# A change to a kernel

A Trainium2 kernel in raw Bass. Each change is traced through the code before it is run; then its result is given, and at the end why.

## The inputs

From the reference program:

~~~python
D_MODEL = 1024
BATCH = 1
SEQ = 512
DEPTH = 2
GRID_W = 64
CTX_LEN = 256
N_MIXERS = 3
N_CONV_LAYERS = (DEPTH + N_MIXERS - 1) // N_MIXERS
N_ATTN_LAYERS = (DEPTH + N_MIXERS - 2) // N_MIXERS
N_LRU_LAYERS = DEPTH // N_MIXERS
N_MOD = 6
EPS = 1e-6
CONV_WIDTH = 31
HEAD_DIM = 64
N_HEADS = D_MODEL // HEAD_DIM
N_KV_HEADS = 4
GQA_GROUP = N_HEADS // N_KV_HEADS
Q_DIM = N_HEADS * HEAD_DIM
KV_DIM = N_KV_HEADS * HEAD_DIM
WINDOW = 128
ATTN_BLOCK = 128
ROPE_BASE = 10000.0
ROPE_PAIRS = HEAD_DIM // 4
D_RNN = D_MODEL
LRU_BLOCKS = 8
LRU_BLOCK_DIM = D_RNN // LRU_BLOCKS
LRU_CONV_W = 4
LRU_C = 8.0
N_EXPERTS = 16
N_GROUPS = 4
EXPERTS_PER_GROUP = N_EXPERTS // N_GROUPS
TOP_K = 2
D_EXPERT = 512
MOE_BLOCK = 128
kernel_name = 'hybrid_conv_swa_rglru_moe_dit'
~~~

The reference program's inputs, by name, type and shape:

~~~text
x: float32 [1, 512, 1024]
c: float32 [1, 1024]
ctx: float32 [1, 256, 1024]
c_ctx: float32 [1024]
w_mod: float32 [2, 1024, 6144]
b_mod: float32 [2, 6144]
norm_mix: float32 [2, 1024]
norm_ffn: float32 [2, 1024]
norm_f: float32 [1024]
conv_pw1: float32 [1, 1024, 2048]
conv_pw1_b: float32 [1, 2048]
conv_dw: float32 [1, 31, 1024]
conv_dw_b: float32 [1, 1024]
conv_ln_g: float32 [1, 1024]
conv_ln_b: float32 [1, 1024]
conv_pw2: float32 [1, 1024, 1024]
conv_pw2_b: float32 [1, 1024]
attn_w_qkv: float32 [1, 1024, 1536]
attn_w_o: float32 [1, 1024, 1024]
attn_sink: float32 [1, 16]
lru_w_in: float32 [0, 1024, 2048]
lru_conv_w: float32 [0, 2, 4, 1024]
lru_conv_b: float32 [0, 2, 1024]
lru_wa: float32 [0, 2, 8, 128, 128]
lru_ba: float32 [0, 2, 1024]
lru_wx: float32 [0, 2, 8, 128, 128]
lru_bx: float32 [0, 2, 1024]
lru_lam: float32 [0, 2, 1024]
lru_w_out: float32 [0, 1024, 1024]
moe_w_router: float32 [1024, 16]
moe_router_bias: float32 [16]
moe_w1: float32 [2, 16, 1024, 512]
moe_w3: float32 [2, 16, 1024, 512]
moe_w2: float32 [2, 16, 512, 1024]
~~~

## The kernel

This version passes the check below. Parts that the changes do not touch are left out, as marked.

~~~python
from contextlib import ExitStack
import numpy as np
import concourse.bass as bass
from concourse import mybir
ALU = mybir.AluOpType
ACT = mybir.ActivationFunctionType
AX = mybir.AxisListType
F32 = mybir.dt.float32
F32R = mybir.dt.float32r
I32 = mybir.dt.int32
U32 = mybir.dt.uint32
P = 128
D = 1024
KT = D // P
SEQ = 512
CTX = 256
CT = CTX // P
LT = SEQ // P
TILES = CT + LT
TOK = TILES * P
# ... lines 21 to 29 left out
DH = 64
NKV = 4
GQ = NH // NKV
NE = 16
NG = 4
FE = 512
MAXB = [TILES * 2 + NE, LT * 2 + NE]
# ... lines 37 to 42 left out
for _n, _w in (("ident", P), ("tri", P), ("pick", 2), ("pick_e", NE), ("tokid", TILES), ("rev4", NG), ("rev16", NE),
               ("iota", P),
               ("thr", TILES), ("mask_mid", 5 * P), ("mask_first", 4 * P), ("cos", LT * DH), ("sin", LT * DH)):
    if _n == "mask_mid":
        EARLY_W = _at
    CW[_n] = (_at, _w)
    _at += _w
CONSTS_W = _at
# ... lines 51 to 82 left out
    def __init__(self, eng, sem, n=0):
        self.eng, self.sem, self.n = eng, sem, n
# ... lines 85 to 88 left out
def build(nc, a, out):
    with ExitStack() as stack:
        def sb(name, shape, dt=F32):
            return stack.enter_context(nc.sbuf_tensor(name, shape, dt))
        def sem(name):
            return stack.enter_context(nc.semaphore(name))
# ... lines 95 to 98 left out
        ones = sb("ones", [P, P])
# ... lines 100 to 109 left out
        spare = sb("spare", [P, 1])
# ... lines 111 to 118 left out
        with ExitStack() as place:
            def shared(name, shape, dt=F32):
                return place.enter_context(nc.sbuf_tensor(name, shape, dt))
            HT = shared("HT", [P, KT, TOK])
            RING = shared("RING", [P, 6, 4096])
            ROWS = shared("ROWS", [P, 6, D])
            AR = shared("AR", [P, 8192])
        with ExitStack() as place:
# ... lines 127 to 140 left out
            XG = shared("XG", [P, D])
            YO = shared("YO", [P, D])
# ... lines 143 to 145 left out
        PS = stack.enter_context(nc.psum_tensor("PS", [P, 8, 512], F32))
        vrow = ROWS[:, 0, 0:4 * P].rearrange("p (a n) -> p a n", a=4)
        PSF = PS[:, :, :].rearrange("p b n -> p (b n)")
        HTF = HT[:, :, :].rearrange("p k n -> p (k n)")
# ... lines 150 to 174 left out
        rowsd = [dram(f"rows_of_layer{L}", [2 * NMOD, D]) for L in range(2)]
        h2d = [dram(f"moe_in{L}", [TOK, D]) for L in range(2)]
        yd = [dram(f"moe_out{L}", [MAXB[L] * P, D]) for L in range(2)]
        def const(name, parts=P):
            at, w = CW[name]
            if at >= EARLY_W:
                return AR[:, 3 * D + at - EARLY_W:3 * D + at - EARLY_W + w]
            return CN[0:parts, at:at + w]
        ident = const("ident")
# ... lines 184 to 191 left out
        def ar(at, shape):
            n = int(np.prod(shape))
            v = AR[:, at:at + n]
# ... lines 195 to 199 left out
        def slot(i, k):
            return RING[:, i, :].rearrange("p (k n) -> p k n", k=k)
        def bc(ap, shape):
            return ap.to_broadcast([P] + list(shape))
        def stream(t):
            return 0 if t < CT else 1
# ... lines 206 to 219 left out
        mod_summed = [sem(f"mod_summed{L}") for L in range(2)]
        mod_cols = [sem(f"mod_cols{L}") for L in range(2)]
# ... lines 222 to 229 stand in the diff
        xn_ready = [sem("xn_ready")] * 2
        xn_turned = [sem("xn_turned")] * 2
        hA_ready = [sem("hA_ready")] * 2
        hB_ready = [sem("hB_ready")] * 2
        before_mixer = [sq_done[0], ms_ready[0], rms_ready[0], xn_ready[0], xn_turned[0], hA_ready[0], hB_ready[0]]
# ... lines 235 to 250 left out
        brow_in = sem("brow_in")
        again = []
# ... lines 253 to 258 stand in the diff
        wr_scaled = both("wr_scaled")
        shift_summed = both("shift_summed")
# ... lines 261 to 308 left out
        w_lo = both("w_lo")
        w2_hi = both("w2_hi")
        w2_lo = both("w2_lo")
        y_out = both("y_out")
        nil_set = both("nil_set")
        nil_out = both("nil_out")
# ... lines 315 to 321 stand in the diff
        roped = sem("roped")
        q_turned = sem("q_turned")
        qA_ready = sem("qA_ready")
        qB_ready = sem("qB_ready")
        k_ready = sem("k_ready")
        v_ready = sem("v_ready")
# ... lines 328 to 345 left out
        def mod_sum(L, at, w=1):
            return PS[:, 7, bass.ds(at * 2 + L * 2 * MCOLS, 2 * w)]
        PARTS = ROWS[:, 0:3, :].rearrange("p a n -> p (a n)")[:, 0:2560].rearrange("p (c n) -> p c n", c=5)
        MODT = ROWS[0:2 * MCOLS, 2, 512:512 + 2 * P].rearrange("p (l n) -> p l n", l=2)
        def mod_rows_sum(pe, bank, w):
            for k in range(KT):
                g = 32 * (k % 4)
                ins = pe.matmul(PS[g:g + 32, bank, :], sc2[:, k, :], w[:, k, :], start=(k < 4), stop=(k >= 4),
# ... lines 354 to 360 left out
        def mod_columns(dve, L, v0, v1):
            st = Steps(dve, dve_step, dve_n[0])
            c0, c1 = v0 * KT, v1 * KT
            pm = mod_sum(L, c0, c1 - c0).rearrange("p (m s) -> p m s", s=2)
            for s in range(2):
                st(nc.vector.tensor_tensor(modc[:, L, s, c0:c1], pm[:, :, s],
                                           cols[:, BM + L * MCOLS + c0:BM + L * MCOLS + c1], ALU.add))
# ... lines 368 to 376 left out
        def mod_rows_turn(pe, L):
            pe.wait_ge(mod_cols[L], 2 - L)
            pe.transpose(PS[0:2 * MCOLS, 4 + L, 0:P], modc[:, L, :, :].rearrange("p s m -> p (s m)"),
                         ident).then_inc(mod_turned, 1)
# ... lines 381 to 385 left out
            eng.dma_start(rowsd[L].rearrange("v (k p) -> (v k) p", p=P), MODT[:, L, :]).then_inc(rows_out, 16)
        def load_row(eng, L, s, v, where, done):
# ... lines 388 to 404 stand in the diff
        def turned_dve(dve, L, u, raw=False):
            s = stream(u)
# ... lines 407 to 418 stand in the diff
        def norm_act(act, L, first_wait, raw=False):
            st = Steps(act, act_step, act_n[0])
# ... lines 421 to 426 left out
            nc.scalar.activation(rstd[:, :], ss[:, :], ACT.Sqrt).then_inc(rms_ready[L], 1)
            for t in range(TILES):
                turned_act(act, L, t, raw)
            act_n[0] = st.n
        def norm_dve(dve, L, raw=False):
            st = Steps(dve, dve_step, dve_n[0])
            dve.wait_ge(sq_done[L], TILES)
            nc.vector.tensor_scalar(ss[:, :], ss[:, :], 1.0 / D, EPS, ALU.mult, ALU.add).then_inc(ms_ready[L], 1)
            dve.wait_ge(rms_ready[L], 1)
            st(nc.vector.reciprocal(rstd[:, :], rstd[:, :]))
            for t in range(TILES + 1):
# ... lines 438 to 440 left out
                    nc.vector.tensor_scalar(XN[:, t % 2, :], X[:, t, :], rstd[:, t:t + 1], None,
                                            ALU.mult).then_inc(xn_ready[L], 1)
# ... lines 443 to 458 stand in the diff
            pw = a["conv_pw1"][0].rearrange("(k p) n -> p k n", p=P)
            for j in js:
                for u in range(2):
                    at = i * 2 * P + (j * P + (1 - u) * D)
                    sp.dma_start(PWB[:, j, u, :, :], pw[:, :, bass.ds(at, P)]).then_inc(pw_in[j], 16)
        with nc.Block() as block:
            @block.sync
            def _(sp):
                sp.dma_start(CN[:, :], a["consts"][:, 0:EARLY_W]).then_inc(par_in, 16)
                for L in range(2):
                    sp.dma_start(vrow[L * MCOLS:(L + 1) * MCOLS, 0, :],
                                 a["b_mod"][L].rearrange("(r q) -> r q", q=P)).then_inc(par_in, 16)
                at = 0
                for n, w in VECS:
                    src = a[n]
                    src = src.rearrange("(r q) -> r q", q=P) if len(src.shape) == 1 else \
                        src.rearrange("l (r q) -> (l r) q", q=P)
                    sp.dma_start(vrow[at:at + w, 1, :], src).then_inc(par_in, 16)
                    at += w
                dw = a["conv_dw"][0].rearrange("t (r q) -> (t r) q", q=P)
                for i in range(2):
                    n = TAPS * KT // 2
                    sp.dma_start(vrow[0:n, 2 + i, :], dw[i * n:(i + 1) * n, :]).then_inc(par_in, 16)
                wm = a["w_mod"][0].rearrange("(k p) n -> p k n", p=P)
                for c in range(4):
                    sp.dma_start(slot(1 + c, KT), wm[:, :, c * 512:(c + 1) * 512]).then_inc(modA_in[c], 16)
                load_pw(sp, 0)
            @block.scalar
            def _(act):
                act.dma_start(X[:, 0:CT, :], a["ctx"][0].rearrange("(t p) d -> p t d", p=P)).then_inc(x_in, 16)
                act.dma_start(X[:, CT:TILES, :], a["x"][0].rearrange("(t p) d -> p t d", p=P)).then_inc(x_in, 16)
                act.dma_start(WRT[:, :, :], a["moe_w_router"].rearrange("(k p) e -> p k e", p=P)).then_inc(par_in, 16)
                act.dma_start(rbias[:, :], a["moe_router_bias"].partition_broadcast(P)).then_inc(par_in, 16)
                act.dma_start(sinkb[:, :], a["attn_sink"][0].partition_broadcast(P)).then_inc(par_in, 16)
                act.wait_ge(par_cols, 2)
                nc.scalar.activation(sgc[:, :], cols[:, VC["c"]:VC["c"] + 2 * KT], ACT.Sigmoid).then_inc(sg_done, 1)
                norm_act(act, 0, lambda e, t: e.wait_ge(x_in, 32) if t == 0 else None, raw=True)
                for c in range(4):
                    act.wait_ge(part_summed, c + 1)
                    nc.scalar.activation(PARTS[:, c, :], PS[:, MOD_BANKS[c], :], ACT.Copy).then_inc(part_copied, 1)
                act.wait_ge(hA_ready[0], TILES)
                act.wait_ge(mod_cols[0], 1)
                for k in range(KT // 2):
                    for s, (t0, t1) in enumerate(((0, CTX), (CTX, TOK))):
                        nc.scalar.activation(HT[:, k, t0:t1], HT[:, k, t0:t1], ACT.Identity,
                                             scale=modc[:, 0, s, KT + k:KT + k + 1], bias=modc[:, 0, s, k:k + 1])
            @block.gpsimd
            def _(pool):
                pool.memset(ones[:, :], 1.0).then_inc(ones_set, 1)
            n_par = 1 + 2 + len(VECS) + 2 + 3
            @block.tensor
            def _(pe):
                pe.wait_ge(par_in, 16 * n_par)
                n = TAPS * KT // 2
                pe.transpose(PS[:, 0, 0:2 * MCOLS], vrow[0:2 * MCOLS, 0, :], CN[0:2 * MCOLS, 0:2 * MCOLS])
                pe.transpose(PS[:, 0, 96:184], vrow[0:88, 1, :], CN[0:88, 0:88])
                for i in range(2):
                    ins = pe.transpose(PS[:, 0, 184 + i * n:184 + (i + 1) * n], vrow[0:n, 2 + i, :], CN[0:n, 0:n])
                ins.then_inc(par_turned, 1)
                pe.wait_ge(sc_ready, 1)
                def add(c):
                    pe.wait_ge(part_copied, c + 1)
                    mod_rows_add(pe, 0, 4 * c, c)
                pe.wait_ge(modA_in[0], 16)
                mod_rows_sum(pe, MOD_BANKS[0], slot(1, KT))
                norm_pe(pe, 0)
                for c in range(1, 4):
                    pe.wait_ge(modA_in[c], 16)
                    if c == 3:
                        pe.wait_ge(part_copied, 1)
                    mod_rows_sum(pe, MOD_BANKS[c], slot(1 + c, KT))
                    add(c - 1)
                add(3)
                pe.wait_ge(part_turned, 4)
                pe.sem_inc(part_turned, 1)
                pe.sem_inc(mod_summed[0], 1)
            @block.vector
            def _(dve):
                nc.vector.memset(sc2[:, :, :], 0.0).then_inc(par_cols, 1)
                dve.wait_ge(par_turned, 1)
                nc.vector.tensor_copy(cols[:, :], PS[:, 0, 0:184 + TAPS * KT]).then_inc(par_cols, 1)
                dve.wait_ge(par_cols, 2)
                dve.wait_ge(sg_done, 1)
                for s, n in ((1, "c"), (0, "c_ctx")):
                    at = VC[n] - VC["c"]
                    ins = nc.vector.tensor_tensor(sc2[:, :, s], cols[:, VC[n]:VC[n] + KT], sgc[:, at:at + KT], ALU.mult)
                ins.then_inc(sc_ready, 1)
                norm_dve(dve, 0, raw=True)
                dve.wait_ge(mod_summed[0], 1)
                mod_columns(dve, 0, 0, 2)
                dve.wait_ge(mod_cols[0], 1)
                dve.wait_ge(hB_ready[0], TILES)
                for k in range(KT // 2, KT):
                    for s, (t0, t1) in enumerate(((0, CTX), (CTX, TOK))):
                        nc.vector.tensor_scalar(HT[:, k, t0:t1], HT[:, k, t0:t1], modc[:, 0, s, KT + k:KT + k + 1],
                                                modc[:, 0, s, k:k + 1], ALU.mult, ALU.add)
# ... lines 555 to 565 left out
        def split_hi(act, L, load, q):
            for p in range(2):
                act.wait_ge((w1_in, w3_in, w2_in)[q][p], load * 16 + 16)
                nc.scalar.activation(part(W_HI[q], p), part(WRAW[q], p), ACT.Copy).then_inc(
# ... lines 570 to 576 left out
        def load_weights(sp, L, e, qs):
            for q in qs:
                src = a[("moe_w1", "moe_w3", "moe_w2")[q]][L].rearrange("e (k p) f -> e p k f", p=P)
                if e:
                    sp.wait_ge((w2_lo if q == 2 else w_lo)[L], e * 2 if q == 2 else e * 4 + (q * 2 - 2))
                kn = FE // P if q == 2 else KT
                for p in range(2):
                    half = slice(p * kn // 2, (p + 1) * kn // 2)
                    sp.dma_start(part(WRAW[q], p).rearrange("p (k f) -> p k f", k=kn // 2),
                                 src[e][:, half, :]).then_inc((w1_in, w3_in, w2_in)[q][p], 16)
        def gather(pool, L):
            src = h2d[L][:, :] if L == 0 else h2d[L][0:SEQ, :]
# ... lines 589 to 604 left out
        def project_and_route(block, L, lhs, weights, bias, tiles, lhs_wait):
# ... lines 606 to 616 left out
            def _(sp):
                sp.wait_ge(rows_out, 32)
                if L == 0:
                    sp.wait_ge(scaled, KT)
                for s in streams:
                    for v, w in zip((2, 4, 3), row[s]):
                        load_row(sp, L, s, v, w, rows_in[L])
                load_weights(sp, L, 0, (0, 1))
                sp.wait_ge(nil_set[L], 1)
                for b in range(NE, nb):
                    sp.dma_start(yd[L][b * P:(b + 1) * P, :].rearrange("p (a n) -> p a n", a=4),
                                 NIL.unsqueeze(1).to_broadcast([P, 4, 256])).then_inc(nil_out[L], 16)
                for i in range(NT):
                    sp.wait_ge(h2_ready[L], i + 1)
                    sp.dma_start(h2d[L][i * P:(i + 1) * P, :], H2[:, i % 2, :]).then_inc(h2_out[L][i % 2], 16)
                for b in range(2):
                    sp.wait_ge(h2_out[L][b], 16 * (NT // 2))
                sp.wait_ge(logits_part[L], NT)
                sp.wait_ge(nil_out[L], 16 * (nb - NE))
                load_weights(sp, L, 0, (2,))
            @block.tensor
            def _(pe):
# ... lines 639 to 664 left out
                def rank(u):
                    pe.wait_ge(chosen[L], u + 1)
                    pe.matmul(RANK, tri, SELM[:, u, :], start=True, stop=False)
                    pe.matmul(RANK, ones[:, :], CUM[:, u, :], start=False, stop=True).then_inc(ranked[L], 1)
# ... lines 669 to 724 left out
                pe.matmul(COUNT, ones[:, :], CUM[:, NT, :], start=True, stop=True).then_inc(counted[L], 1)
# ... lines 726 to 733 left out
            def _(act):
# ... lines 735 to 744 left out
                for i in range(NT):
# ... lines 746 to 751 left out
                    nc.scalar.activation(XTB[:, i % 2, 0:4, :], PS[:, 4, :].rearrange("p (k n) -> p k n", k=4),
                                         ACT.Copy).then_inc(xA_copied[L], 1)
                    square(i, 1)
                    act.wait_ge(f_ms[L], i + 1)
                    nc.scalar.activation(rstd[:, t:t + 1], ss[:, t:t + 1], ACT.Sqrt).then_inc(f_rms[L], 1)
# ... lines 757 to 760 left out
                    nc.scalar.activation(LOGT[:, i % 2, :], PS[:, 6, 0:P], ACT.Copy).then_inc(logits_copied[L], 1)
# ... lines 762 to 776 left out
            def _(pool):
                G_ = nc.gpsimd
                for u in range(NT - 1):
                    pool.wait_ge(dests_ready[L], u + 1)
                    pick(pool, G_, u, lane_set, 4 * u, picks_early)
                pool.wait_ge(idx_ready[L], 1)
                pool.tensor_copy(icur[:, :], IDX[:, 0:1]).then_inc(idx_first[L], 1)
                pool.wait_ge(idx_first[L], 1)
                for b in range(2):
                    pool.wait_ge(h2_out[L][b], 16 * (NT // 2))
                gather(pool, L)
            @block.vector
            def _(dve):
# ... lines 790 to 864 left out
                def shift_h2(i):
                    h2 = H2[:, i % 2, :]
                    V_.tensor_tensor(h2, h2, ROWS[:, row[stream(tiles[i])][2], :], ALU.add).then_inc(h2_ready[L], 1)
# ... lines 868 to 870 left out
                dve.wait_ge(rows_in[L], 16 * 3 * len(streams))
# ... lines 872 to 957 left out
        with nc.Block() as block:
            @block.sync
            def _(sp):
                wm = [a["w_mod"][L].rearrange("(k p) n -> p k n", p=P) for L in range(2)]
                for one in before_mixer:
                    sp.sem_clear(one)
# ... lines 964 to 1024 left out
            def _(act):
                def copy_part(i, c):
                    act.wait_ge(part_summed, i * 5 + (5 + c))
                    act.wait_ge(part_turned, i * 5 + (1 + c))
                    nc.scalar.activation(PARTS[:, c, :], PS[:, 6, :], ACT.Copy).then_inc(part_copied, 1)
# ... lines 1030 to 1048 left out
                nc.scalar.activation(STD, STD, ACT.Sqrt).then_inc(std_ready, 1)
# ... lines 1050 to 1055 left out
            def _(dve):
                nc.vector.memset(UP[:, :, :], 0.0).then_inc(conv_step, 1)
                for one in glu_done + [conv_done]:
                    dve.sem_inc(one, 1)
                with dve.Fori(0, KT // 2) as i:
                    base = dve.snap(i * NSTEP + 1)
                    n = 0
                    for j in range(2):
# ... lines 1064 to 1075 left out
                        for k in range(TAPS):
# ... lines 1077 to 1084 left out
                            elif k == 1:
# ... lines 1086 to 1097 left out
                for f in range(KT):
                    nc.vector.scalar_tensor_tensor(out=V[:, f, :], in0=MEAN, scalar=-1.0 / D, in1=V[:, f, :],
# ... lines 1100 to 1104 left out
                nc.vector.tensor_scalar(STD, VAR, 1.0 / D, EPS, ALU.mult, ALU.add).then_inc(var_ready, 1)
# ... lines 1106 to 1112 left out
            def lhs0(i, k):
                at = i * P if i < CT else LAT0 + (i - CT) * P
                return V[:, k, at:at + P]
            def wait0(pe, k):
                if k == 0:
                    pe.wait_ge(w_in[0], 32)
# ... lines 1119 to 1124 stand in the diff
                return eng.value_load(INFO[0:1, N_BLOCKS:N_BLOCKS + 1], min_val=NE, max_val=nb)
            def last_block(eng):
# ... lines 1127 to 1131 left out
            with nc.Block() as block:
                @block.sync
                def _(sp):
                    n = blocks(sp)
                    load_weights(sp, L, 1, (0, 1))
                    for e in range(2, NE):
# ... lines 1138 to 1148 stand in the diff
                def _(pool):
                    n = blocks(pool)
                    with pool.Fori(1, n + 1) as b:
                        place = place_of(pool, b)
                        pool.wait_ge(xg_in[L], b * 16)
                        pool.wait_ge(xg_turned[L], b)
                        pool.wait_ge(info_ready[L], 1)
                        pool.tensor_copy(icur[:, :], IDX[:, bass.ds(place, 1)]).then_inc(idx_set[L], 1)
                        pool.wait_ge(info_ready[L], 1)
                        pool.wait_ge(idx_set[L], b)
                        gather(pool, L)
                    pool.wait_ge(xg_in[L], n * 16 + 16)
                @block.tensor
                def _(pe):
                    n = blocks(pe)
                    def turn_x(b):
                        pe.wait_ge(xg_in[L], b * 16 + 16)
                        for k in range(KT):
                            ins = pe.transpose(PS[:, 3 + k // 4, (k % 4) * P:(k % 4 + 1) * P],
                                               XG[:, k * P:(k + 1) * P], ident)
# ... lines 1169 to 1173 left out
                    def up(load, q, bank, done):
                        for k in range(KT):
                            if k % 4 == 0:
                                pe.wait_ge(w_lo[L], split_count(q, load) + (k // 4 - 1))
                            ins = product(bank, XHI[:, k, :], XLO[:, k, :], q, k * FE, k == 0, k == KT - 1)
                        ins.then_inc(done[L], 1)
                    def turn_hid(b):
                        pe.wait_ge(hid_ready[L], b + 1)
                        for k in range(FE // P):
                            ins = pe.transpose(PHB[:, k * P:(k + 1) * P], HID[:, k * P:(k + 1) * P], ident)
                        ins.then_inc(hid_turned[L], 1)
                    def down(b, load):
                        pe.wait_ge(w2_lo[L], split_count(2, load))
# ... lines 1187 to 1189 left out
                        for c in range(2):
                            for k in range(FE // P):
                                ins = product(PS[:, 5 + c, :], HHI[:, k, :], HLO[:, k, :], 2, k * D + c * 512,
# ... lines 1193 to 1215 left out
                def _(act):
# ... lines 1217 to 1225 left out
                    def x_hi(b):
# ... lines 1227 to 1229 left out
                        nc.scalar.activation(XHI[:, :, :],
                                             PS[:, 3:5, :].rearrange("p a (k n) -> p (a k) n", k=4),
                                             ACT.Copy).then_inc(xTa[L], 1)
# ... lines 1233 to 1237 left out
                    def hid_hi(b):
                        act.wait_ge(hid_turned[L], b + 1)
                        nc.scalar.activation(HHI[:, :, :], PHB.rearrange("p (k n) -> p k n", k=4),
                                             ACT.Copy).then_inc(hT_ready[L], 1)
                    def y_store(b, rows):
# ... lines 1243 to 1245 left out
                        nc.scalar.activation(YO[:, :].rearrange("p (a n) -> p a n", a=2), PS[:, 5:7, :],
                                             ACT.Copy).then_inc(ya_ready[L], 1)
                        act.wait_ge(ya_ready[L], b + 1)
                        act.dma_start(yd[L][rows, :], YO[:, :]).then_inc(y_out[L], 16)
                    x_hi(0)
                    silu(0)
                    def block_step(b, rows):
# ... lines 1253 to 1256 left out
                        if rows is not None:
# ... lines 1258 to 1334 left out
                    hid_lo(last)
        combine_norm = [(sq_done[1], ms_ready[1], rms_ready[1]), (f_sq[1], f_ms[1], f_rms[1])]
# ... lines 1337 to 1353 stand in the diff
                    act.wait_ge(x_done[L], i)
                    if i >= 2:
                        act.wait_ge(sq, 2 * base + i - 1)
                    nc.scalar.activation(JUNK, X[:, t, :], ACT.Square, accum_out=ss[:, t:t + 1]).then_inc(sq, 1)
                    act.wait_ge(combine_norm[L][1], base + i)
                    nc.scalar.activation(rstd[:, t:t + 1], ss[:, t:t + 1], ACT.Sqrt).then_inc(rms, 1)
                if i >= 2:
                    after(i - 2)
        def combine_dve(dve, L, tiles, base, after, last):
            sq, ms, rms = combine_norm[L]
# ... lines 1364 to 1370 stand in the diff
                    st(nc.vector.scalar_tensor_tensor(out=c1, in0=c2, scalar=GATE[:, 1, i:i + 1], in1=c1,
                                                      op0=ALU.mult, op1=ALU.add))
                if 1 <= i <= len(tiles):
                    t = tiles[i - 1]
                    dve.wait_ge(sq, 2 * base + i)
# ... lines 1376 to 1382 stand in the diff
                    dve.wait_ge(rms, base + i)
                    st(nc.vector.reciprocal(rstd[:, t:t + 1], rstd[:, t:t + 1]))
# ... lines 1385 to 1389 left out
        QT = RING[:, 3, :].rearrange("p (r n) -> p r n", r=8)
        KTT = ar(0, [2, TOK])
        VT = ar(2 * TOK, [TILES, NKV * DH])
# ... lines 1393 to 1399 stand in the diff
        sink_of, neg_sink = (AR[:, 5 * D + 3 * HEADS + i * NH:5 * D + 3 * HEADS + (i + 1) * NH] for i in range(2))
# ... lines 1401 to 1413 stand in the diff
                    if u >= 2:
                        dve.wait_ge(xn_turned[1], u - 1)
# ... lines 1416 to 1487 stand in the diff
                                            sinkb[:, :].rearrange("p (x b r) -> p x r b", x=2, b=2), by, None,
                                            ALU.mult).then_inc(sinks_placed, 1)
                dve.wait_ge(tables_in, 16)
                def copies(u):
                    dve.wait_ge(q_turned, u + 1)
                    if u >= CT:
                        j = u - CT
                        nc.vector.tensor_copy(QT[:, 4:8, j * P:(j + 1) * P],
                                              PS[:, 4, :].rearrange("p (k n) -> p k n", k=4)).then_inc(qB_ready, 1)
                    nc.vector.tensor_copy(KTT[:, :, u * P:(u + 1) * P],
                                          PS[:, 5, 0:2 * P].rearrange("p (k n) -> p k n", k=2)).then_inc(k_ready, 1)
# ... lines 1499 to 1505 stand in the diff
                        continue
                    j = t - CT
# ... lines 1508 to 1518 left out
                    for p2 in range(2):
                        s0 = p2 * 512
                        to = RO[:, s0:s0 + 512].rearrange("p (r b n) -> p b r n", r=GQ, b=2)
                        i1, i2 = (z[:, s0:s0 + 512].rearrange("p (b r n) -> p b r n", b=2, r=GQ) for z in (RT1, RT2))
                        st(nc.vector.tensor_tensor(to, i1, i2, ALU.add))
                    nc.vector.tensor_tensor(RO[:, D:D + 256], RT1[:, D:D + 256], RT2[:, D:D + 256],
                                            ALU.add).then_inc(roped, 1)
                    copies(t)
                dve_n[0] = st.n
        SS = HT[:, :, :].rearrange("p k n -> p (k n)")[:, 0:6 * 640].rearrange("p (b n) -> p b n", b=6)
        PT = RING[:, 2, 0:4 * 640].rearrange("p (b n) -> p b n", b=4)
        OT = RING[:, 0, :].rearrange("p (j k n) -> p j k n", j=LT, k=KT)
        WO = [slot(4, 4), slot(5, 4)]
        STEPS_A = LT * PAIRS_Q
        def span(j):
            return [0, 1] + [CT + m for m in range(max(j - 1, 0), min(j + 2, LT))]
# ... lines 1535 to 1537 left out
        def spread_at(s):
            j, p = s // PAIRS_Q - 1, s % PAIRS_Q
            return [(j, p - 2)] if 0 <= j < LT - 1 and 2 <= p < 6 else []
        SPREAD = [x for s in range(STEPS_A) for x in spread_at(s)]
        assert len(SPREAD) == 4 * (LT - 1)
        WIDE = RING[:, 1, :].rearrange("p (j k n) -> p j k n", j=LT, k=KT)
# ... lines 1544 to 1549 stand in the diff
                        sp.dma_start(WO[x][b * DH:(b + 1) * DH, :, :], wo[x, b]).then_inc(w_in[1], 16)
            @block.tensor
            def _(pe):
                for s in range(STEPS_A + 3):
                    if s < STEPS_A:
# ... lines 1555 to 1558 left out
                        for c0, c1 in ((0, 2), (2, 4), (4, 5)):
                            if c0 >= len(tl):
                                continue
                            for b in range(2):
                                h = b * DH
                                ins = pe.matmul(PSF[:, 1024 * b + c0 * P:1024 * b + c1 * P],
                                                QT[h:h + DH, x * GQ + r, j * P:(j + 1) * P],
                                                KTT[h:h + DH, x, tl[c0] * P:(tl[c0] + c1 - c0) * P],
                                                start=True, stop=True)
                                if c1 == len(tl):
                                    ins.then_inc(scored, 1)
                    u = s - 2
                    if 0 <= u < STEPS_A:
# ... lines 1572 to 1576 left out
                        for b in range(2):
                            for c in range(4):
                                ins = pe.transpose(PS[:, 4 + b, c * P:(c + 1) * P],
                                                   SS[:, 2 * (u % 3) + b, c * P:(c + 1) * P], ident)
                        if n == 5:
                            if spread_at(s - 1):
                                pe.wait_ge(o_normed, SPREAD.index(spread_at(s - 1)[0]) + 1)
                            for b in range(2):
                                ins = pe.transpose(PS[:, 6, b * P:(b + 1) * P], SS[:, 2 * (u % 3) + b, 512:640], ident)
                        ins.then_inc(p_turned, 1)
                    if s == STEPS_A + 2:
                        pe.wait_ge(inv_wide, LT)
                        for k in range(KT):
                            ins = pe.transpose(PS[:, k // 4, (k % 4) * P:(k % 4 + 1) * P], WIDE[:, LT - 1, k, :], ident)
                        ins.then_inc(inv_spread, 1)
                    u = s - 3
                    if u >= 0:
# ... lines 1594 to 1599 left out
                        for c, t in enumerate(tl):
                            for b in range(2):
                                kv = (2 * x + b) * DH
                                ins = pe.matmul(PS[b * DH:(b + 1) * DH, 7, r * P:(r + 1) * P],
                                                VT[:, t, kv:kv + DH], PT[:, 2 * (u % 2) + b, c * P:(c + 1) * P],
                                                start=(c == 0), stop=(c == len(tl) - 1), tile_position=(0, b * DH))
                        ins.then_inc(av_done, 1)
                    for j, k in spread_at(s):
# ... lines 1608 to 1612 left out
                        for c in range(2):
                            ins = pe.transpose(PS[:, 6, (2 + c) * P:(3 + c) * P], WIDE[:, j, 2 * k + c, :], ident)
                        ins.then_inc(inv_spread, 1)
            @block.gpsimd
            def _(pool):
                for j in range(LT):
                    pool.wait_ge(total_inv, j + 1)
                    pool.tensor_copy(WIDE[:, j, :, :].rearrange("p k (c d) -> p (k c) d", c=2),
                                     bc(den[:, j * NH:(j + 1) * NH].unsqueeze(2), [NH, DH])).then_inc(inv_wide, 1)
            @block.vector
            def _(dve):
                st = Steps(dve, dve_step, dve_n[0])
                dve.wait_ge(sinks_placed, 2)
                for s in range(STEPS_A + 3):
                    if s < STEPS_A:
# ... lines 1628 to 1632 left out
                        for b in range(2):
# ... lines 1634 to 1636 left out
                            nc.vector.tensor_tensor_reduce(
                                out=SS[:, 2 * (s % 3) + b, 0:w], in0=PSF[:, 1024 * b:1024 * b + w], in1=mask,
# ... lines 1639 to 1672 left out
                dve.wait_ge(o_taken, 2 * LT)
                o = OT[:, LT - 1, :, :]
                nc.vector.tensor_tensor(o, o, PSF[:, 0:D].rearrange("p (k n) -> p k n", k=KT), ALU.mult).then_inc(
# ... lines 1676 to 1703 left out
        def wait1(pe, k):
            if k == 0:
                pe.wait_ge(w_in[1], 64)
                pe.wait_ge(o_normed, 4 * (LT - 1) + 1)
# ... lines 1708 to 1711 left out
        with nc.Block() as block:
            @block.gpsimd
            def _(pool):
                combine_pool(pool, 1, lat)
            @block.vector
            def _(dve):
                def store_ready(i):
                    t = lat[i]
                    nc.vector.scalar_tensor_tensor(out=X[:, t, :], in0=X[:, t, :], scalar=rstd[:, t:t + 1],
                                                   in1=ROWS[:, 0, :], op0=ALU.mult, op1=ALU.mult).then_inc(scaled, 1)
                combine_dve(dve, 1, lat, LT, store_ready, lambda i: None)
            @block.scalar
            def _(act):
                combine_act(act, 1, lat, LT, lambda i: None)
            @block.sync
            def _(sp):
                o = out[0].rearrange("(t p) d -> t p d", p=P)
                for i, t in enumerate(lat):
                    sp.wait_ge(scaled, KT + i + 1)
                    sp.dma_start(o[i], X[:, t, :]).then_inc(out_sem, 16)
                sp.wait_ge(out_sem, 16 * LT)
# ... lines 1733 to 1748 left out
~~~

## The check

Each version is built for the chip and then run in the instruction-level simulator with its race detector on. The run must end, and the outputs must be finite and agree with the reference within bounds. A version can fail by a data race, a semaphore race, a deadlock, NaN or inf, wrong values, a read of memory that it has not written, or a refusal by the build. The simulator fills memory that was never written with NaN and refuses most reads of bytes that still belong to an earlier tile. The race detector takes semaphore waits and drains, with what follows from them, as order. Queue order serves between TensorE's matmuls and transposes, except in the row-tile case below; on another engine it does not order a compute instruction's write after an earlier compute instruction's read, whatever the distance. It also counts as data races, when nothing orders them, two engines on one PSUM bank and 32-partition quadrant, reads included; two matmuls from different row tiles of one tiling mode into one bank and quadrant; and two Pool instructions in which different Q7 cores both read or both write the same 16 partitions, the cores being counted from each operand's start partition. A wait on an engine's compute instruction covers its earlier compute instructions. Most reads of SBUF or PSUM bytes last written under another tensor's name are refused, padding included.

## Change 1, to the kernel above

~~~diff
--- before.py
+++ after.py
@@ -222,8 +222,6 @@
         mod_turned = sem("mod_turned")
         mod_rows = sem("mod_rows")
         rows_out = sem("rows_out")
-        rows_in = [sem(f"rows_in{L}") for L in range(2)]
-        gates_in = [sem(f"gates_in{L}") for L in range(2)]
         sq_done = [sem("sq_done")] * 2
         ms_ready = [sem("ms_ready")] * 2
         rms_ready = [sem("rms_ready")] * 2
@@ -253,6 +251,8 @@
         def both(name):
             again.append(sem(name))
             return [again[-1]] * 2
+        rows_in = both("rows_in")
+        gates_in = both("gates_in")
         y_summed = both("y_summed")
         y_used = both("y_used")
         x_new = both("x_new")
@@ -315,7 +315,7 @@
         choices_in = [sem(f"choices_in{i}") for i in range(TILES)]
         c1_gated = both("choice1_gated")
         x_done = both("x_done")
-        wqkv_in = sem("wqkv_in")
+        wqkv_in = [sem(f"wqkv_in{c}") for c in range(3)]
         tables_in = sem("tables_in")
         qkv_summed = sem("qkv_summed")
         qkv_tok = sem("qkv_tok")
@@ -388,17 +388,21 @@
             eng.dma_start(ROWS[:, where, :], rowsd[L][s * NMOD + v, :].partition_broadcast(P)).then_inc(done, 16)
         XN = ar(0, [2, D])
         JUNK = ar(2 * D, [D])
-        CG = RING[:, 3:6, :].rearrange("p a (b n) -> p (a b) n", b=4)
+        def choice(q):
+            return RING[:, (0, 3, 4)[q // 4], (q % 4) * D:(q % 4 + 1) * D]
+        QKV_SLOT = (1, 5, 2)
+        def norm_bank(L, t):
+            return 4 * (t % 2) if L == 0 else 4 + 2 * (t % 2)
         def turned_act(act, L, t, raw=False):
             s = stream(t)
             act.wait_ge(xn_turned[L], t + 1)
             if raw:
                 nc.scalar.activation(HT[:, 0:4, t * P:(t + 1) * P],
-                                     PS[:, 4 * (t % 2), :].rearrange("p (k n) -> p k n", k=4),
+                                     PS[:, norm_bank(L, t), :].rearrange("p (k n) -> p k n", k=4),
                                      ACT.Copy).then_inc(hA_ready[L], 1)
                 return
             for k in range(KT // 2):
-                ins = nc.scalar.activation(HT[:, k, t * P:(t + 1) * P], PS[:, 4 * (t % 2), k * P:(k + 1) * P],
+                ins = nc.scalar.activation(HT[:, k, t * P:(t + 1) * P], PS[:, norm_bank(L, t), k * P:(k + 1) * P],
                                            ACT.Identity, scale=modc[:, L, s, KT + k:KT + k + 1],
                                            bias=modc[:, L, s, k:k + 1])
             ins.then_inc(hA_ready[L], 1)
@@ -407,12 +411,12 @@
             dve.wait_ge(xn_turned[L], u + 1)
             if raw:
                 nc.vector.tensor_copy(HT[:, 4:8, u * P:(u + 1) * P],
-                                      PS[:, 4 * (u % 2) + 1, :].rearrange("p (k n) -> p k n", k=4)).then_inc(
+                                      PS[:, norm_bank(L, u) + 1, :].rearrange("p (k n) -> p k n", k=4)).then_inc(
                                           hB_ready[L], 1)
                 return
             for k in range(KT // 2, KT):
                 kk = k - KT // 2
-                ins = nc.vector.tensor_scalar(HT[:, k, u * P:(u + 1) * P], PS[:, 4 * (u % 2) + 1, kk * P:(kk + 1) * P],
+                ins = nc.vector.tensor_scalar(HT[:, k, u * P:(u + 1) * P], PS[:, norm_bank(L, u) + 1, kk * P:(kk + 1) * P],
                                               modc[:, L, s, KT + k:KT + k + 1], modc[:, L, s, k:k + 1],
                                               ALU.mult, ALU.add)
             ins.then_inc(hB_ready[L], 1)
@@ -443,16 +447,18 @@
                 if t >= 1:
                     turned_dve(dve, L, t - 1, raw)
             dve_n[0] = st.n
-        def norm_pe(pe, L):
+        def norm_pe(pe, L, beside=None):
             for t in range(TILES):
                 pe.wait_ge(xn_ready[L], t + 1)
                 if t >= 2:
                     pe.wait_ge(hA_ready[L], t - 1)
                     pe.wait_ge(hB_ready[L], t - 1)
                 for k in range(KT):
-                    ins = pe.transpose(PS[:, 4 * (t % 2) + k // 4, (k % 4) * P:(k % 4 + 1) * P],
+                    ins = pe.transpose(PS[:, norm_bank(L, t) + k // 4, (k % 4) * P:(k % 4 + 1) * P],
                                        XN[:, t % 2, k * P:(k + 1) * P], ident)
                 ins.then_inc(xn_turned[L], 1)
+                if beside is not None:
+                    beside(t)
         MOD_BANKS = (2, 3, 6, 2)
         PWB = RING[:, 0, :].rearrange("p (j u k n) -> p j u k n", j=2, u=2, k=KT)
         def load_pw(sp, i, js=range(2)):
@@ -1119,6 +1125,9 @@
                 pe.wait_ge(z_ready, k + 1)
             project_and_route(block, 0, lhs0, lambda k: Wpw2[k // 4][:, k % 4, :], BROW, list(range(TILES)), wait0)
         PU1, PU3, PHB = PS[:, 0, :], PS[:, 1, :], PS[:, 2, :]
+        def load_qkv(sp, c):
+            wq = a["attn_w_qkv"][0].rearrange("(k p) n -> p k n", p=P)
+            sp.dma_start(slot(QKV_SLOT[c], KT), wq[:, :, c * 512:(c + 1) * 512]).then_inc(wqkv_in[c], 16)
         def moe_blocks(L):
             nb = MAXB[L]
             def blocks(eng):
@@ -1138,11 +1147,17 @@
                         load_weights(sp, L, e, (0, 1))
                         load_weights(sp, L, e - 1, (2,))
                     load_weights(sp, L, NE - 1, (2,))
+                    if L == 0:
+                        sp.wait_ge(w_lo[L], 4 * NE)
+                        load_qkv(sp, 2)
+                        sp.wait_ge(w2_lo[L], 2 * NE)
+                        load_qkv(sp, 0)
                     rows = sp.compute_val(n * 16)
                     sp.wait_ge(y_out[L], rows)
-                    load_row(sp, L, 1, 5, 1, gates_in[L])
+                    load_row(sp, L, 1, 5, 5, gates_in[L])
                     if L == 0:
-                        load_row(sp, L, 0, 5, 0, gates_in[L])
+                        load_row(sp, L, 0, 5, 4, gates_in[L])
+                        load_qkv(sp, 1)
                     else:
                         sp.dma_start(ROWS[:, 0, :], a["norm_f"].partition_broadcast(P)).then_inc(gates_in[L], 16)
                 @block.gpsimd
@@ -1337,17 +1352,18 @@
         def combine_pool(pool, L, tiles):
             for i in range(len(tiles)):
                 for c in range(2):
-                    pool.indirect_dma_start(out=CG[:, 2 * i + c, :], out_offset=None, in_=yd[L],
+                    pool.indirect_dma_start(out=choice(2 * i + c), out_offset=None, in_=yd[L],
                                             in_offset=bass.IndirectOffsetOnAxis(ap=DST[:, c, i:i + 1], axis=0)
                                             ).then_inc(choices_in[i], 16)
             for i in range(len(tiles)):
                 pool.wait_ge(choices_in[i], 32 * (L + 1))
         def combine_act(act, L, tiles, base, after):
             sq, _, rms = combine_norm[L]
+            nc.scalar.activation(spare[:, :], ones[:, 0:1], ACT.Sqrt)
             for i in range(len(tiles) + 2):
                 if i < len(tiles):
                     act.wait_ge(choices_in[i], 32 * (L + 1))
-                    nc.scalar.activation(CG[:, 2 * i, :], CG[:, 2 * i, :], ACT.Copy,
+                    nc.scalar.activation(choice(2 * i), choice(2 * i), ACT.Copy,
                                          scale=GATE[:, 0, i:i + 1]).then_inc(c1_gated[L], 1)
                 if 1 <= i <= len(tiles):
                     t = tiles[i - 1]
@@ -1364,7 +1380,7 @@
             st = Steps(dve, dve_step, dve_n[0])
             dve.wait_ge(gates_in[L], 32)
             for i in range(len(tiles) + 2):
-                c1, c2 = (CG[:, 2 * i + c, :] if i < len(tiles) else None for c in range(2))
+                c1, c2 = (choice(2 * i + c) if i < len(tiles) else None for c in range(2))
                 if i < len(tiles):
                     dve.wait_ge(choices_in[i], 32 * (L + 1))
                     dve.wait_ge(c1_gated[L], i + 1)
@@ -1376,7 +1392,7 @@
                     nc.vector.tensor_scalar(ss[:, t:t + 1], ss[:, t:t + 1], 1.0 / D, EPS, ALU.mult,
                                             ALU.add).then_inc(ms, 1)
                 if i < len(tiles):
-                    st(nc.vector.tensor_tensor(c1, c1, ROWS[:, stream(tiles[i]), :], ALU.mult))
+                    st(nc.vector.tensor_tensor(c1, c1, ROWS[:, 4 + stream(tiles[i]), :], ALU.mult))
                     nc.vector.tensor_tensor(X[:, tiles[i], :], X[:, tiles[i], :], c1, ALU.add).then_inc(x_done[L], 1)
                 if 1 <= i <= len(tiles):
                     t = tiles[i - 1]
@@ -1393,7 +1409,8 @@
         QKV = ROWS[:, 0:3, :].rearrange("p a n -> p (a n)").rearrange("p (b n) -> p b n", b=2)
         RT1 = ROWS[:, 3:5, :].rearrange("p a n -> p (a n)")[:, 0:1280]
         RT2 = ROWS[:, 4:6, :].rearrange("p a n -> p (a n)")[:, 512:512 + 1280]
-        RO = RING[:, 5, 0:1280]
+        RO = RING[:, 4, 0:1280]
+        KVC = AR[:, 6 * D:7 * D].rearrange("p (b n) -> p b n", b=CT)
         PAIRS_Q = NH // 2
         HEADS = LT * NH
         neg_max, rsum, den = (AR[:, 5 * D + i * HEADS:5 * D + (i + 1) * HEADS] for i in range(3))
@@ -1401,13 +1418,82 @@
         with nc.Block() as block:
             @block.sync
             def _(sp):
-                wq = a["attn_w_qkv"][0].rearrange("(k p) n -> p k n", p=P)
-                sp.wait_ge(choices_in[3], 32)
-                for c in range(3):
-                    sp.dma_start(slot(c, KT), wq[:, :, c * 512:(c + 1) * 512]).then_inc(wqkv_in, 16)
+                sp.dma_start(AR[:, 3 * D:3 * D + CONSTS_W - EARLY_W], a["consts"][:, EARLY_W:CONSTS_W]).then_inc(
+                    tables_in, 16)
             @block.gpsimd
             def _(pool):
                 combine_pool(pool, 0, list(range(TILES)))
+            @block.tensor
+            def _(pe):
+                def turn(u):
+                    j = max(u - CT, 0)
+                    pe.wait_ge(roped, u + 1)
+                    if u:
+                        pe.wait_ge(k_ready, u)
+                        pe.wait_ge(qA_ready, j)
+                        pe.wait_ge(qB_ready, j)
+                    src = KVC[:, u, 0:256] if u < CT else RO[:, D:D + 256]
+                    if u >= CT:
+                        for r in range(8):
+                            pe.transpose(PS[:, 3 + r // 4, (r % 4) * P:(r % 4 + 1) * P],
+                                         RO[:, r * P:(r + 1) * P], ident)
+                    for r in range(2):
+                        ins = pe.transpose(PS[:, 5, r * P:(r + 1) * P], src[:, r * P:(r + 1) * P], ident)
+                    ins.then_inc(q_turned, 1)
+                def project(t, c, bank, free):
+                    pe.wait_ge(wqkv_in[c], 16)
+                    pe.wait_ge(hA_ready[1], t + 1)
+                    pe.wait_ge(hB_ready[1], t + 1)
+                    if free:
+                        pe.wait_ge(qkv_tok, free)
+                    for k in range(KT):
+                        ins = pe.matmul(PS[:, bank, :], HT[:, k, t * P:(t + 1) * P], slot(QKV_SLOT[c], KT)[:, k, :],
+                                        start=(k == 0), stop=(k == KT - 1))
+                    return ins
+                def beside(t):
+                    if t in (1, 2):
+                        project(t - 1, 2, 3 - t, 0).then_inc(qkv_summed, 1)
+                    elif t == 3:
+                        project(CT, 2, 2, 1)
+                    elif t == 4:
+                        project(CT, 0, 0, 0)
+                norm_pe(pe, 1, beside)
+                project(CT, 1, 1, 2).then_inc(qkv_summed, 1)
+                for u in range(CT):
+                    turn(u)
+                for t in range(CT + 1, TILES):
+                    for c in (2, 0, 1):
+                        ins = project(t, c, c, t)
+                    ins.then_inc(qkv_summed, 1)
+                    turn(t - 1)
+                turn(TILES - 1)
+            @block.scalar
+            def _(act):
+                def take(t):
+                    act.wait_ge(qkv_summed, t + 1)
+                    if t < CT:
+                        nc.scalar.activation(KVC[:, t, :], PS[:, 2 - t, :], ACT.Copy).then_inc(qkv_tok, 1)
+                        return
+                    j = t - CT
+                    if j >= 2:
+                        act.wait_ge(roped, t - 1)
+                        act.wait_ge(v_ready, t - 1)
+                    nc.scalar.activation(QKV[:, j % 2, :], PSF[:, 0:1536], ACT.Copy).then_inc(qkv_tok, 1)
+                def first_q(u):
+                    act.wait_ge(q_turned, u + 1)
+                    j = u - CT
+                    nc.scalar.activation(QT[:, 0:4, j * P:(j + 1) * P], PS[:, 3, :].rearrange("p (k n) -> p k n", k=4),
+                                         ACT.Copy).then_inc(qA_ready, 1)
+                def beside(u):
+                    turned_act(act, 1, u)
+                    if u in (2, 4):
+                        take(u // 2 - 1)
+                combine_act(act, 0, list(range(TILES)), 0, beside)
+                for t in range(CT, TILES):
+                    take(t)
+                    if t > CT:
+                        first_q(t - 1)
+                first_q(TILES - 1)
             @block.vector
             def _(dve):
                 def normed(u):
@@ -1416,72 +1502,6 @@
                     nc.vector.tensor_scalar(XN[:, u % 2, :], X[:, u, :], rstd[:, u:u + 1], None,
                                             ALU.mult).then_inc(xn_ready[1], 1)
                 combine_dve(dve, 0, list(range(TILES)), 0, normed, lambda u: turned_dve(dve, 1, u))
-            @block.scalar
-            def _(act):
-                combine_act(act, 0, list(range(TILES)), 0, lambda u: turned_act(act, 1, u))
-            @block.tensor
-            def _(pe):
-                norm_pe(pe, 1)
-        with nc.Block() as block:
-            @block.sync
-            def _(sp):
-                for one in again:
-                    sp.sem_clear(one)
-                sp.dma_start(AR[:, 3 * D:3 * D + CONSTS_W - EARLY_W], a["consts"][:, EARLY_W:CONSTS_W]).then_inc(
-                    tables_in, 16)
-            @block.tensor
-            def _(pe):
-                pe.wait_ge(wqkv_in, 48)
-                def turn(u):
-                    i = max(u - CT, 0)
-                    pe.wait_ge(roped, u + 1)
-                    if u:
-                        pe.wait_ge(k_ready, u)
-                        pe.wait_ge(qA_ready, max(u - CT, 0))
-                        pe.wait_ge(qB_ready, max(u - CT, 0))
-                    src = QKV[:, u % 2, D:D + 256] if u < CT else RO[:, D:D + 256]
-                    if u >= CT:
-                        for r in range(8):
-                            pe.transpose(PS[:, 3 + r // 4, (r % 4) * P:(r % 4 + 1) * P],
-                                         RO[:, r * P:(r + 1) * P], ident)
-                    for r in range(2):
-                        ins = pe.transpose(PS[:, 5, r * P:(r + 1) * P], src[:, r * P:(r + 1) * P], ident)
-                    ins.then_inc(q_turned, 1)
-                for t in range(TILES + 1):
-                    if t < TILES:
-                        if t:
-                            pe.wait_ge(qkv_tok, t)
-                        for c in range(3) if t >= CT else (2,):
-                            for k in range(KT):
-                                ins = pe.matmul(PS[:, c, :], HT[:, k, t * P:(t + 1) * P], slot(c, KT)[:, k, :],
-                                                start=(k == 0), stop=(k == KT - 1))
-                        ins.then_inc(qkv_summed, 1)
-                    if t >= 1:
-                        turn(t - 1)
-            @block.scalar
-            def _(act):
-                for t in range(TILES):
-                    act.wait_ge(qkv_summed, t + 1)
-                    if t >= 2:
-                        act.wait_ge(roped, t - 1)
-                        act.wait_ge(v_ready, t - 1)
-                        act.wait_ge(q_turned, t - 1)
-                    c0 = 0 if t >= CT else 2
-                    nc.scalar.activation(QKV[:, t % 2, c0 * 512:1536], PSF[:, c0 * 512:1536], ACT.Copy).then_inc(
-                        qkv_tok, 1)
-                    if t > CT:
-                        u = t - 1
-                        act.wait_ge(q_turned, u + 1)
-                        j = u - CT
-                        nc.scalar.activation(QT[:, 0:4, j * P:(j + 1) * P],
-                                             PS[:, 3, :].rearrange("p (k n) -> p k n", k=4), ACT.Copy).then_inc(
-                                                 qA_ready, 1)
-                act.wait_ge(q_turned, TILES)
-                j = LT - 1
-                nc.scalar.activation(QT[:, 0:4, j * P:(j + 1) * P], PS[:, 3, :].rearrange("p (k n) -> p k n", k=4),
-                                     ACT.Copy).then_inc(qA_ready, 1)
-            @block.vector
-            def _(dve):
                 st = Steps(dve, dve_step, dve_n[0])
                 for to, by in ((sink_of, 1.0), (neg_sink, -1.0)):
                     nc.vector.tensor_scalar(to.rearrange("p (x r b) -> p x r b", x=2, r=GQ),
@@ -1499,7 +1519,8 @@
                 for t in range(TILES):
                     dve.wait_ge(qkv_tok, t + 1)
                     q = QKV[:, t % 2, :]
-                    nc.vector.tensor_copy(VT[:, t, :], q[:, D + 256:1536]).then_inc(v_ready, 1)
+                    v = KVC[:, t, 256:512] if t < CT else q[:, D + 256:1536]
+                    nc.vector.tensor_copy(VT[:, t, :], v).then_inc(v_ready, 1)
                     if t < CT:
                         nc.vector.engine_nop().then_inc(roped, 1)
                         copies(t)
@@ -1544,6 +1565,8 @@
         with nc.Block() as block:
             @block.sync
             def _(sp):
+                for one in again:
+                    sp.sem_clear(one)
                 wo = a["attn_w_o"][0].rearrange("(x b r d) n -> x b d r n", x=2, b=2, r=GQ)
                 for x in range(2):
                     for b in range(2):
~~~

### Trace

1. Hunks in order.
 - `rows_in`, `gates_in` become one semaphore each through `both`, so they join `again`.
 - `wqkv_in` becomes three semaphores.
 - `CG` becomes `choice(q)` in RING slots 0, 3, 4. `QKV_SLOT = (1, 5, 2)`. `norm_bank` gives 4 or 6 for layer 1.
 - `norm_pe` gains `beside`.
 - `load_qkv` moves into layer 0's expert block. Gate rows move to ROWS 4, 5.
 - `combine_act` gains a Sqrt into `spare`.
 - `RO` moves to RING slot 4. `KVC` is new, at AR 6D..7D.
 - The combine block and the projection block merge. The clears of `again` move to the attention block.

2. `choice`: q runs 0..11, q//4 in 0..2, so slots 0, 3, 4 each hold four 1024-wide rows (4096). The attention slots 1, 5, 2 are disjoint from them. Layer 1 uses q 0..7, slots 0 and 3. Shapes agree.

3. Does `load_qkv` overwrite a live expert buffer? `load_qkv(2)` writes slot 2 after `w_lo >= 4*NE` = 64. `load_weights` waits `w_lo >= e*4 + (q*2-2)` for q 0, 1, so `w_lo` counts four per expert and 64 means the last w1/w3 low split is done. The raw buffers are then free; where WRAW, W_HI, W_LO lie is left out. `load_qkv(0)` writes slot 1 after `w2_lo >= 32`, two per expert, so the raw w2 buffer is free. `load_qkv(1)` writes slot 5 after `y_out >= n*16`, when every block has stored. This grading fits raw w1/w3 in slot 2, raw w2 in slot 1, and slot 5 in something used by matmuls until the last block. The layout is left out, so this rests on the fitting waits.

4. Gate rows: `load_row(..., 5, 5)` and `(…, 5, 4)` write ROWS 5 and 4; the reader uses `4 + stream(...)`: stream 1 gives 5, stream 0 gives 4. `dve.wait_ge(gates_in[L], 32)` covers two loads. Layer 1: row 5 plus `norm_f` into ROWS 0, two loads, 32. `store_ready` reads ROWS 0. These match.

5. Shared `rows_in`/`gates_in`: layer 0 reaches 16*3*2 = 96 on `rows_in`, waited by `dve.wait_ge(rows_in[L], 16*3*len(streams))`; it is cleared in the attention block. Layer 1 needs 48. Layer 1's loads come in `project_and_route`, a later block. The clear in the attention block follows a Block boundary after the merged block. Does any wait on a member of `again` remain in the attention block? Its printed waits are `scored, p_turned, o_normed, inv_wide, av_done, sinks_placed, total_inv, o_taken`, not visibly `both` names. The `w_in[1]` increment follows the clears on the same engine. Formerly the clear sat in a block after combine; its users (`c1_gated`, `x_done`, `sq` combine) are now in the merged block, which ends before the attention block. This closes by the block boundary.

6. Which semaphores does the merged block use that reset? `before_mixer` shares `xn_ready`, `xn_turned`, `hA_ready`, `hB_ready` and is cleared by `sp.sem_clear(one)` in the mixer block, so layer 1 counts from 0. `hA_ready[1] >= t+1` in `project` counts properly.

7. PSUM in the merged block. `norm_bank(1,t)` gives 4, 6, 4, 6, 4, 6, plus one: banks 4, 5 and 6, 7. `beside`, by hand:
 - t=1: `project(0, 2, 2, 0)`: bank 2, waits `hA, hB >= 1`; increments `qkv_summed` to 1.
 - t=2: `project(1, 2, 1, 0)`: bank 1, waits 2; `qkv_summed` 2.
 - t=3: `project(2, 2, 2, 1)`: bank 2 after `qkv_tok >= 1`.
 - t=4: `project(2, 0, 0, 0)`: bank 0.
 - After: `project(2, 1, 1, 2)`: bank 1 after `qkv_tok >= 2`; `qkv_summed` 3.
 Act's `take(0)` reads bank `2 - t` = 2 and `take(1)` reads bank 1. Matches.

8. Deadlock? PE at t=3 waits `xn_ready >= 4`, `hA >= 2`, then `hA >= 3` and `qkv_tok >= 1`. Act's `beside(2)` does `turned_act(2)`, needing `xn_turned >= 3`, then `take(0)`, needing `qkv_summed >= 1`; PE issued both by t=2. `project(1)` at t=2 waits `hA, hB >= 2`, from act's and dve's u=1. `take(0)` precedes act's step for tile 3. At t=4: `hA >= 3` and project(2) again. Act's `beside(4)`: `take(1)` needs `qkv_summed >= 2`, given at t=2. No cycle.
 Does DVE stall? `turned_dve(u)` needs only `xn_turned`. At t=5 PE needs `xn_ready >= 6`, for which `normed(5)` waits `xn_turned[1] >= 4`, given at t=3.

9. Projection tail. `turn(0)`: waits `roped >= 1`; DVE increments after `qkv_tok >= 1`, with `engine_nop`. It reads `KVC[:, 0, 0:256]`, ordered by ACT's `qkv_tok` through DVE's `roped`. It writes bank 5, last read by DVE in `turned_dve(4)`; PE waited `hB_ready[1] >= 3` for t=2 and `t-1` = 4 for t=5. Tile 4 uses banks 4, 5. Is `hB >= 5` known? DVE's `roped` increment follows `turned_dve(4)` in program order on DVE, and a wait on an engine's compute instruction covers its earlier compute instructions. Bank 4 in `turn(2)` holds the ACT read of tile 4; `qkv_tok >= 3` (ACT later) reaches DVE, then `roped >= 3`. Closed.
 For t=3: `project(3, 2, 2, 3)` waits `qkv_tok >= 3`, ACT's `take(2)` reading banks 0..2; `hA, hB >= 4`. Its transposes and copies then run: `take(3)` at j=1 writes QKV 1; at j=2 waits `roped >= 3`, `v_ready >= 3`, tile 2's use of QKV 0. DVE reads `QKV[:, t % 2]` with CT=2 even, so j%2 = t%2. Good.

10. Deadlock in the tail: PE t=3 project, then `turn(2)` waits `roped >= 3`, `k_ready >= 2`, `qA_ready >= 0`. ACT: `take(2)`, `take(3)`, `first_q(2)` needing `q_turned >= 3`. PE t=4 waits `qkv_tok >= 4` from `take(3)`, then `turn(3)` waits `qA_ready >= 1` from `first_q(2)`. PE t=4 project is before; ACT `take(4)` comes after `first_q(2)`. Live.

11. SBUF overlap. `QKV` is ROWS 0:3; RT1 is ROWS 3 to 4.25; RT2 from ROWS 4.5. Gate rows 4, 5 are read by DVE in combine; DVE writes RT1/RT2 later. Same-engine write after read is not ordered by queue, so a chain is needed: the gate multiply runs through `st(...)`, whose steps carry increments and are followed by more `st` and cross-engine waits: `dve.wait_ge(rms...)` follows `sq`, which follows `x_done`. Closed.
 QT is RING slot 3, holding choices 4..7 (tiles 2, 3). ACT/DVE write QT after `q_turned`; DVE's reads of choices 4..7 precede `x_done`. RO is slot 4, choices 8..11, last read on DVE before `x_done >= 6`, to which ACT's `sq` and DVE's wait return. Closed.

12. AR. XN is 0..2D, JUNK 2D..3D, the tables start at 3D, `neg_max` from 5D, KVC 6D..7D, AR 8D wide. KTT is 0..2*768 = 1536 and VT from 1536 to 1536 + 6*256 = 3072 = 3D. VT lies over XN and JUNK. Does `VT[:, 0]` (1536..1792, in XN's second half) follow PE's reads of XN 1 for tile 5? DVE runs `turned_dve(5)` in combine, waiting `xn_turned[1] >= 6`. Closed. JUNK was written by ACT `Square`; VT t≥2 writes there after `sq` waits. KTT over XN likewise.
 Tables: 4D minus? `CONSTS_W - EARLY_W` is mask_mid 640? `EARLY_W` is set at mask_mid, so 640 + 512 + 256 + 256 = 1664: 3D..4736, below 5D = 5120. Load now runs during combine. Which earlier bytes lie there? The AR layout in the expert block is left out, but the block boundary orders it. `neg_max, rsum, den` 5D + 3*64, sinks 32 more: below 6D. KVC is free of all.

13. HT and attention semaphores: `tables_in` wait is `dve.wait_ge(tables_in, 16)`. `wqkv_in[c]` is waited at 16 each. `SS` lies over HT, written in the next block. `choices_in` not in `again`; layer 1 waits 64, unchanged.

14. Does slot 0, 3 or 4 have a pending access when the pool's gathers start? The block boundary after the experts closes it; the `load_qkv` DMAs left in flight hit only slots 1, 5, 2. DMAs to ROWS 4, 5 are waited by `gates_in`. Does ROWS 4, 5 conflict with the expert block's XG/YO or the rows of `project_and_route`? XG, YO share the second placement, whose addresses overlay something left out. If XG/YO overlay ROWS, `load_row` follows `y_out >= n*16`, so YO's last store is done; XG's last gather is `n*16+16`, prefetched beyond the last block. The pool gather at b = n fills XG.

15. Follow that: `Fori(1, n+1)` gathers b=1..n, then `pool.wait_ge(xg_in[L], n*16+16)`, so an extra gather or last block exists. DVE ends with `hid_lo(last)`; whether the last gather may trail `y_out >= n*16` depends on left-out lines. ROWS 0 and 1 were already written at this point; 4 and 5 differ only if XG or YO lies there. The names also matter: "Most reads of SBUF or PSUM bytes last written under another tensor's name are refused", yet ROWS is rewritten in full before reading.

16. The Sqrt into `spare` reads `ones[:, 0:1]`, set in the first block. `spare` [P,1] other writers on ACT: its other writes lie in other blocks, so a block boundary orders them against this one, and `spare` has no printed reader. Legal.

17. Weighing: no printed fault. Riskiest are the early `load_qkv` into slots 2, 1, 5, graded by `w_lo >= 64`, `w2_lo >= 32` and `y_out`, and the gate rows beside XG/YO. Splitting the hi parts is ordered before lo. The forecast is that it passes, with a race in the early weight loads the main remaining chance.

Verdict before the run: it passes the check (chance of passing: 66 in 100).

### Result

The version passed the check. It also gave the right result on a Trainium2 chip.

## Why change 1 passed

A near version deadlocked:

~~~text
DeadlockException: Deadlock detected!
simulate(): machine quiescent with 15 timeline(s) still parked — deadlock:
  Core 0: PE waits for ACT, ACT waits for PE.
  The program has branches, so an instruction said to be still to come may never run.
  Core 0: PE is stuck at I-4132 (EventSemaphore, just before kernel.py:1450):
~~~

From that version to this one:

~~~diff
--- before.py
+++ after.py
@@ -1443,6 +1443,6 @@
                 def project(t, c, bank, free):
                     pe.wait_ge(wqkv_in[c], 16)
-                    pe.wait_ge(hA_ready[1], TILES + t + 1)
-                    pe.wait_ge(hB_ready[1], TILES + t + 1)
+                    pe.wait_ge(hA_ready[1], t + 1)
+                    pe.wait_ge(hB_ready[1], t + 1)
                     if free:
                         pe.wait_ge(qkv_tok, free)
~~~

The place most easily broken is the baseline in `project`. `hA_ready` and `hB_ready` are each one semaphore for both layers (`[sem("hA_ready")] * 2`). Layer 0 raises each by `TILES` = 6. But both stand in `before_mixer`, and the mixer block runs `for one in before_mixer: sp.sem_clear(one)`. Layer 1 therefore counts from 0, and `pe.wait_ge(hA_ready[1], t + 1)` is met exactly when ACT has written its half of tile t into HT; `hB_ready` does the same for DVE's half.

The near version waits for `TILES + t + 1`. Its first call, `project(0, 2, 2, 0)` from `beside(1)`, needs 7. PE has then turned tiles 0 and 1 only, so ACT can raise `hA_ready` to 2 at most. ACT's `turned_act` for tile 2 waits `xn_turned` >= 3, which PE would give after this call. Even a whole layer reaches just 6. That is the reported cycle, "PE waits for ACT, ACT waits for PE", with PE parked at an EventSemaphore; the message names no semaphore, so `hA_ready` is the likely one.

The deciding rule comes from the code: a threshold must use the count that stands after the last clear. Here `t + 1` agrees with `norm_pe`, which waits `t - 1` on the same semaphores. The passing version also ran correctly on a chip.

The trace in hindsight. Step 6 decided it: it named the clear in the mixer block and the count from 0; step 8 then ran PE and ACT through the early projections.

A step is false. Step 5: "Its printed waits are `scored, p_turned, o_normed, inv_wide, av_done, sinks_placed, total_inv, o_taken`". `scored`, `p_turned` and `av_done` are printed there only as increments; the printed waits are on `o_normed`, `inv_wide`, `total_inv`, `sinks_placed` and `o_taken`. The same step also counts `sq` among the users of the `again` clear, but layer 0's combine takes `sq_done[1]` from `combine_norm`, and `sq_done` stands in `before_mixer` and is not made through `both`.

Step 3 guessed the layout of the raw weight buffers, and steps 12, 14 and 15 leave buffer placements and block tails open because those lines are left out. For this run, the pass settles the doubts about the early `load_qkv` transfers and ROWS 4 and 5 beside XG and YO; it does not show which line orders them.

To carry over. When new waits are added on a semaphore that two layers share, find its last clear and count increments from there, then check that the first wait can be reached before the waiting engine has issued its next work.
